# A change to a kernel

A Trainium2 kernel in Tile for eight cores. Each change is traced through the code before it is run; then its result is given, and at the end why.

## The inputs

From the reference program:

~~~python
D_MODEL = 2048
BATCH = 1
SEQ = 512
DEPTH = 1
PLE_DIM = 256
CHUNK = 128
SGU_GROUPS = 8
SGU_GROUP_DIM = 128
SGU_WIDTH = SGU_GROUPS * SGU_GROUP_DIM
SB_HEADS = 8
SB_HEAD_DIM = 128
SB_WIDTH = SB_HEADS * SB_HEAD_DIM
Q_BLOCK = 128
FFN_HIDDEN = ((8 * D_MODEL + 3 * 256 - 1) // (3 * 256)) * 256
EPS = 1e-6
IN_COLS = 2 * SGU_WIDTH + 3 * SB_WIDTH + 2 * D_MODEL
kernel_name = "hybrid_sgu_stickbreaking_block"
_drawn_inputs = setup_float32
def setup_float32(seed: int = 0) -> dict:
    key = jax.random.key(0)
    ks = jax.random.split(key, 20)
    f = jnp.float32
    def nrm(k, shape, fan_in):
        return jax.random.normal(k, shape, f) * (fan_in ** -0.5)
    def gain(k, shape):
        return 1.0 + 0.05 * jax.random.normal(k, shape, f)
    return {
        "x": jax.random.normal(ks[0], (BATCH, SEQ, D_MODEL), f),
        "p": jax.random.normal(ks[1], (DEPTH, BATCH, SEQ, PLE_DIM), f),
        "attn_norm_g": gain(ks[2], (DEPTH, D_MODEL)),
        "w_in": nrm(ks[3], (DEPTH, D_MODEL, IN_COLS), D_MODEL),
        "sgu_norm_g": gain(ks[4], (DEPTH, SGU_GROUPS, SGU_GROUP_DIM)),
        "w_s": nrm(ks[5], (DEPTH, SGU_GROUPS, CHUNK, CHUNK), CHUNK),
        "b_s": 1.0 + 0.1 * jax.random.normal(ks[6], (DEPTH, SGU_GROUPS, CHUNK), f),
        "q_norm_g": gain(ks[7], (DEPTH, SB_HEAD_DIM)),
        "k_norm_g": gain(ks[8], (DEPTH, SB_HEAD_DIM)),
        "w_up_a": nrm(ks[9], (DEPTH, SGU_WIDTH, D_MODEL), SGU_WIDTH),
        "w_up_b": nrm(ks[10], (DEPTH, SB_WIDTH, D_MODEL), SB_WIDTH),
        "w_o": nrm(ks[11], (DEPTH, D_MODEL, D_MODEL), D_MODEL),
        "ffn_norm_g": gain(ks[12], (DEPTH, D_MODEL)),
        "w_ffn_in": nrm(ks[13], (DEPTH, D_MODEL, 2 * FFN_HIDDEN), D_MODEL),
        "w_ffn_out": nrm(ks[14], (DEPTH, FFN_HIDDEN, D_MODEL), FFN_HIDDEN),
        "ple_norm_g": gain(ks[15], (DEPTH, D_MODEL)),
        "w_ple_gate": nrm(ks[16], (DEPTH, D_MODEL, D_MODEL), D_MODEL),
        "w_ple": nrm(ks[17], (DEPTH, PLE_DIM, D_MODEL), PLE_DIM),
    }
def setup_float32(seed=0):
    import zlib
    import numpy as np
    out = dict(_drawn_inputs(seed))
    spreads = {}
    factors = {'sgu_norm_g': 5.143, 'q_norm_g': 7.316, 'k_norm_g': 7.445, 'ple_norm_g': 22.925}
    for name, (base, spread) in spreads.items():
        noise = np.random.default_rng([zlib.crc32(name.encode()), seed]).standard_normal(out[name].shape)
        drawn = base * np.exp(spread * noise) if base else spread * noise
        out[name] = __import__('jax').numpy.asarray(drawn.astype(out[name].dtype))
    for name, factor in factors.items():
        out[name] = (out[name] * factor).astype(out[name].dtype)
    return out
def setup_inputs():
    return {k: jnp.asarray(v).astype(jnp.bfloat16) for k, v in setup_float32(0).items()}
~~~

## The kernel

This version passes the check below.

~~~python
from concourse import bass, mybir
import concourse.tile as tile
BF = mybir.dt.bfloat16
F32 = mybir.dt.float32
AF = mybir.ActivationFunctionType
OP = mybir.AluOpType
GROUPS = [list(range(8))]
ALL = ("core_a", "core_b", "hbm")
EPS = 1e-6
D = 2048
KT = 16
FF = 5632
FL = 704
CH = 256
DEPTH = 4
NB = 6
def input_shard_spec():
    return {
        "w_s": (None, ALL, None, None),
        "b_s": (None, ALL, None),
        "sgu_norm_g": (None, ALL, None),
        "w_up_a": (None, None, ALL),
        "w_up_b": (None, None, ALL),
        "w_o": (None, None, ALL),
        "w_ffn_out": (None, ALL, None),
    }
def kernel(tc, ins, outs):
    nc = tc.nc
    out = outs[0]
    x = ins["x"][0]
    w_in = ins["w_in"][0]
    w_ff = ins["w_ffn_in"][0]
    sp_pid = nc.sync.partition_id()
    ve_pid = nc.vector.partition_id()
    ac_pid = nc.scalar.partition_id()
    from contextlib import ExitStack
    with ExitStack() as es:
        cp = es.enter_context(tc.tile_pool(name="cst", bufs=1))
        wp = es.enter_context(tc.tile_pool(name="wts", bufs=1))
        a8 = es.enter_context(tc.tile_pool(name="a8", bufs=4))
        a4 = es.enter_context(tc.tile_pool(name="a4", bufs=10))
        kp = es.enter_context(tc.tile_pool(name="keep", bufs=1))
        sp = es.enter_context(tc.tile_pool(name="work", bufs=2))
        pm = es.enter_context(tc.tile_pool(name="pm", bufs=NB, space=bass.MemoryType.PSUM))
        pt = es.enter_context(tc.tile_pool(name="pt", bufs=2, space=bass.MemoryType.PSUM))
        def big8(name, shape=None, dt=BF):
            return a8.tile(shape or [128, 4128], dt, name=name, tag="a8")
        def big4(name):
            return a4.tile([128, 2048], BF, name=name, tag="a4")
        def bank(name, dt=F32):
            return pm.tile([128, 512 if dt == F32 else 1024], dt, name=name, tag="pm")
        def tbank(name):
            return pt.tile([128, 1024], BF, name=name, tag="pt")
        ident = cp.tile([128, 128], BF, name="ident")
        ident2 = cp.tile([128, 128], BF, name="ident2")
        identf = cp.tile([128, 128], F32, name="identf")
        tri = cp.tile([128, 128], BF, name="tri")
        nones = cp.tile([128, 128], BF, name="nones")
        onesf = cp.tile([128, 128], F32, name="onesf")
        onec = cp.tile([128, 2], BF, name="onec")
        mask = cp.tile([128, 2, 256], BF, name="mask")
        mhalf = cp.tile([128, 6], F32, name="mhalf")
        for t, v in ((ident, 1.0), (ident2, 2.0), (identf, 1.0)):
            nc.gpsimd.memset(t[:], 0.0)
            nc.gpsimd.affine_select(out=t[:], in_=t[:], compare_op=OP.not_equal, fill=v, base=0,
                                    pattern=[[-1, 128]], channel_multiplier=1)
        nc.gpsimd.memset(mhalf[:], -0.5)
        nc.gpsimd.memset(tri[:], -1.0)
        nc.gpsimd.affine_select(out=tri[:], in_=tri[:], compare_op=OP.is_gt, fill=0.0, base=0,
                                pattern=[[-1, 128]], channel_multiplier=1)
        nc.vector.memset(nones[:], -1.0)
        nc.vector.memset(onesf[:], 1.0)
        nc.vector.memset(onec[:], 1.0)
        nc.gpsimd.memset(mask[:], 1.0)
        nc.gpsimd.affine_select(out=mask[:, 0, :], in_=mask[:, 0, :], compare_op=OP.is_gt, fill=0.0, base=0,
                                pattern=[[1, 256]], channel_multiplier=-1)
        nc.gpsimd.affine_select(out=mask[:, 1, :], in_=mask[:, 1, :], compare_op=OP.is_gt, fill=0.0, base=-128,
                                pattern=[[1, 256]], channel_multiplier=-1)
        gr = cp.tile([64, 128], BF, name="gr")
        grA = cp.tile([16, 128], BF, name="grA")
        nc.vector.memset(gr[:], 0.0)
        nc.scalar.dma_start(out=grA[:], in_=ins["attn_norm_g"][0].rearrange("(k p) -> k p", p=128))
        ws = cp.tile([128, 128], BF, name="ws")
        bB = cp.tile([128, 128], BF, name="bB")
        xt = {}
        loads = []
        ev = {}
        ld = {"t": 2.0, "depth": DEPTH}
        def load(o, i_, nm=None, mb=1.0, half=False):
            b = nc.sync.dma_start(out=o, in_=i_)
            n_ = ld["depth"]
            if len(loads) >= n_:
                tc.add_manual_dep(b.ins, loads[-n_].ins.name,
                                  mybir.DependencyInfo(mybir.DependencyClass.Sync, mybir.DependencyReason.DATA),
                                  reason="bounded loads in flight")
            loads.append(b)
            ld["t"] += mb * (6.2 if half else 3.1)
            if nm:
                ev[nm] = ld["t"] + 1.0
        def load_x(t):
            xt[t] = big4(f"xt{t}")
            load(xt[t][:], x[128 * t:128 * t + 128, :], f"x{t}", 0.5)
        wn = wp.tile([128, KT, 512], BF, name="wn", tag="wA", bufs=1)
        wu = wp.tile([128, KT, 128], BF, name="wu", tag="wu", bufs=1)
        wg = wp.tile([128, KT, 512], BF, name="wg", tag="wB", bufs=1)
        wua, wub = big4("wua"), big4("wub")
        wos = [big4("wo0"), big4("wo1")]
        wo3 = [t[:].rearrange("p (k c) -> p k c", k=8) for t in wos]
        wf = [wp.tile([128, 2, 2 * FL], BF, name=f"wf{i}", tag="wf", bufs=8) for i in range(8)]
        def rows(ap, k0, k1):
            return ap[128 * k0:128 * k1].rearrange("(k p) c -> p k c", p=128)
        wfd = ins["w_ffn_out"][0]
        def load_wg(h):
            for g in range(2):
                load(wg[:, 8 * g:8 * g + 8, 256 * h:256 * h + 256],
                     rows(w_in[:, bass.ds(sp_pid * 256 + 5120 + 2048 * h, 256)], 8 * g, 8 * g + 8), f"wg{h}{g}", 0.5)
        load_x(0)
        load_x(1)
        load_wg(0)
        load_x(2)
        load_x(3)
        for i, nm in enumerate(("ffn_norm_g", "ple_norm_g")):
            nc.sync.dma_start(out=gr[16 * i:16 * i + 16, :], in_=ins[nm][0].rearrange("(k p) -> k p", p=128))
        for i, nm in enumerate(("sgu_norm_g", "q_norm_g", "k_norm_g")):
            nc.sync.dma_start(out=gr[32 + i:33 + i, :], in_=ins[nm][0:1, :] if i else ins[nm][0])
        nc.sync.dma_start(out=ws[:], in_=ins["w_s"][0, 0])
        nc.sync.dma_start(out=bB[:], in_=ins["b_s"][0, 0].partition_broadcast(128))
        load_wg(1)
        for s in range(4):
            for q in range(4):
                load(wn[:, 4 * s:4 * s + 4, 128 * q:128 * q + 128],
                     rows(w_in[:, bass.ds(sp_pid * 128 + 1024 * (q + 1), 128)], 4 * s, 4 * s + 4), f"wn{s}", 0.125, True)
        for h in range(2):
            load(wu[:, 8 * h:8 * h + 8, :], rows(w_in[:, bass.ds(sp_pid * 128, 128)], 8 * h, 8 * h + 8), "wu", 0.25, True)
        xo = cp.tile([128, 4, 256], BF, name="xo")
        for i, w_ in enumerate((wua, wub)):
            load(w_[:].rearrange("p (k c) -> p k c", k=8), rows(ins[("w_up_a", "w_up_b")[i]][0], 0, 8), f"wup{i}", 0.5)
        for h in range(2):
            load(wo3[h], rows(ins["w_o"][0], 8 * h, 8 * h + 8), "wo", 0.5)
        load(xo[:], rows(x[:, bass.ds(sp_pid * 256, 256)], 0, 4), "xo", 0.25)
        for i in range(8):
            load(wf[i][:, :, 0:FL], rows(w_ff[:, bass.ds(sp_pid * FL, FL)], 2 * i, 2 * i + 2), None, 0.35)
            load(wf[i][:, :, FL + 64:2 * FL],
                 rows(w_ff[:, bass.ds(sp_pid * FL + FF, 640)], 2 * i, 2 * i + 2), None, 0.32)
            load(wf[i][:, :, FL:FL + 64],
                 rows(w_ff[:, bass.ds(sp_pid * FL + (FF + 640), 64)], 2 * i, 2 * i + 2), f"wf{i}", 0.07)
        nc.scalar.preload_act_table_set("gelu_apprx_tanh_and_others")
        pg = tbank("pg")
        nc.tensor.transpose(pg[:, 0:16], grA[:], ident[0:16, 0:16])
        gA = cp.tile([128, 16], F32, name="gA")
        nc.vector.tensor_copy(gA[:], pg[:, 0:16])
        gT = cp.tile([128, 64], F32, name="gT")
        gF, gP, gS = gT[:, 0:16], gT[:, 16:32], gT[:, 32:33]
        gqk = cp.tile([128, 1], F32, name="gqk")
        gFo = cp.tile([128, 2], F32, name="gFo")
        wsT = cp.tile([128, 128], BF, name="wsT")
        kT = kp.tile([128, 512], BF, name="kT")
        vA = kp.tile([128, 4, 128], BF, name="vA")
        def rsqrt(ss, n, scale, eps, nm):
            ms = sp.tile([128, n], F32, name="ms_" + nm, tag="ms")
            nc.vector.tensor_scalar(ms[:], ss, scale, eps, OP.mult, OP.add)
            r = sp.tile([128, n], F32, name="r_" + nm, tag="rs", bufs=4)
            nc.gpsimd.tensor_tensor(r[:], ms[:], mhalf[:, 0:n], OP.pow)
            return r
        st = {}
        clk = [0.0]
        free = [NB]
        act_set = ["gelu_apprx_tanh_and_others"]
        lock = []
        def mm(o, l, r, n, start, stop, **kw):
            nc.tensor.matmul(o, l, r, start=start, stop=stop, **kw)
            clk[0] += n * 0.000512
        def tr(o, i_, idn, cost=0.107):
            nc.tensor.transpose(o, i_, idn)
            clk[0] += cost
        def post(nm, lat=0.0):
            ev[nm] = clk[0] + lat
        def acq(n=1):
            while free[0] < n:
                yield lambda: free[0] >= n
            free[0] -= n
        def rel(n=1):
            free[0] += n
        SETS = {AF.Gelu_apprx_tanh: ("gelu_apprx_tanh_and_others",), AF.Exp: ("natural_log_exp_and_others",),
                AF.Ln: ("natural_log_exp_and_others",), AF.Silu: ("silu_and_others",),
                AF.Tanh: ("gelu_apprx_tanh_and_others", "silu_and_others")}
        def tact(o, i_, f, **kw):
            if act_set[0] not in SETS[f]:
                act_set[0] = SETS[f][-1 if "attn1" in ev else 0]
                nc.scalar.preload_act_table_set(act_set[0])
            nc.scalar.activation(o, i_, f, **kw)
        def unlocked():
            while lock:
                yield lambda: not lock
        def when(c):
            if c is None:
                return 0.0
            if isinstance(c, str):
                return ev.get(c)
            if callable(c):
                return 0.0 if c() else None
            return c
        def run(gens):
            live = [[g, None] for g in gens]
            while live:
                best, soon = None, None
                for e in live:
                    w = when(e[1])
                    if w is None:
                        continue
                    if w <= clk[0]:
                        best = e
                        break
                    if soon is None or w < soon:
                        soon = w
                if best is None:
                    assert soon is not None, "nothing can run"
                    clk[0] = soon
                    continue
                try:
                    best[1] = next(best[0])
                except StopIteration:
                    live.remove(best)
        def exchange(dst, src, sem_tag, **pat):
            with tc.collective(replica_groups=GROUPS, shared_outs=[dst], sems=1, stream=sem_tag) as cc:
                inc = cc.remote_dma_broadcast_einops(dst, src, remote_sem=cc.sems[0], **pat)
                cc.wait_inc(cc.sems[0], inc, acquire=[dst])
        def g_x(t):
            c, tt = t // 2, t % 2
            yield f"x{t}"
            if tt == 0:
                st["h", c] = big8(f"hT{c}")[:, 0:4096].rearrange("p (k t) -> p k t", k=KT)
            h3 = st["h", c]
            xx = xt[t]
            s1 = sp.tile([128, 1], F32, name=f"s1{t}", tag="s1")
            s2 = sp.tile([128, 2], F32, name=f"s2{t}", tag="s2")
            jk = [sp.tile([128, 1024], BF, name=f"jk{t}{h}", tag="f512", bufs=4) for h in range(2)]
            nc.scalar.activation(jk[0][:], xx[:, 0:1024], AF.Square, accum_out=s2[:, 0:1])
            if t == 0:
                nc.vector.scalar_tensor_tensor(jk[1][:], xx[:, 1024:2048], 1.0, xx[:, 1024:2048],
                                               OP.mult, OP.mult, accum_out=s2[:, 1:2])
            else:
                nc.scalar.activation(jk[1][:], xx[:, 1024:2048], AF.Square, accum_out=s2[:, 1:2])
                yield clk[0] + 2.5
            nc.vector.tensor_add(s1[:], s2[:, 0:1], s2[:, 1:2])
            r = rsqrt(s1[:], 1, 1.0 / D, EPS, f"x{t}")
            nc.vector.tensor_scalar(xx[:], xx[:], r[:, 0:1], None, OP.mult)
            yield clk[0] + (3.5 if t == 0 else 2.0)
            for g in range(2):
                pb = tbank(f"px{t}{g}")
                p3 = pb[:].rearrange("p (k t) -> p k t", k=8)
                for k in range(8):
                    kk = 8 * g + k
                    tr(p3[:, k, :], xx[:, 128 * kk:128 * kk + 128], ident[:])
                if g and t in (0, 2):
                    for k in range(8):
                        nc.scalar.mul(h3[:, 8 + k, 128 * tt:128 * tt + 128], p3[:, k, :], gA[:, 8 + k:9 + k])
                else:
                    nc.vector.tensor_tensor(h3[:, 8 * g:8 * g + 8, 128 * tt:128 * tt + 128], p3,
                                            gA[:, 8 * g:8 * g + 8].unsqueeze(2).to_broadcast([128, 8, 128]), OP.mult)
                if g == 0:
                    yield None
            post(f"h{t}", 1.3)
        def g_ws():
            yield ev["x3"] + 3.0
            pw = tbank("pw")
            nc.tensor.transpose(pw[:, 0:128], ws[:], ident[:])
            nc.tensor.transpose(pw[:, 128:192], gr[:], ident[0:64, 0:64])
            nc.vector.tensor_copy(gT[:], pw[:, 128:192])
            nc.vector.scalar_tensor_tensor(gqk[:], gT[:, 33:34], 128.0 ** -0.5, gT[:, 34:35], OP.mult, OP.mult)
            nc.vector.tensor_scalar(gFo[:], gF[:, bass.ds(ve_pid * 2, 2)], 0.5, None, OP.mult)
            nc.vector.tensor_copy(wsT[:], pw[:, 0:128])
            nc.gpsimd.affine_select(out=wsT[:], in_=wsT[:], compare_op=OP.is_ge, fill=0.0, base=0,
                                    pattern=[[1, 128]], channel_multiplier=-1)
        def g_nat(c):
            yield f"h{2 * c}"
            yield f"h{2 * c + 1}"
            yield "wn0"
            yield from acq(2)
            h3 = st["h", c]
            pss = [bank(f"pn{2 * c + tt}") for tt in range(2)]
            for s in range(4):
                yield f"wn{s}"
                for tt in range(2):
                    for k in range(4 * s, 4 * s + 4):
                        mm(pss[tt][:], h3[:, k, 128 * tt:128 * tt + 128], wn[:, k, :], 512, k == 0, k == KT - 1)
                    yield None
            qT = sp.tile([128, 256], BF, name=f"qT{c}", tag="k2", bufs=6)
            st["qT", c] = qT
            vns, qk = [], []
            yield from unlocked()
            s6 = sp.tile([128, 2, 3], F32, name=f"s6{c}", tag="s3")
            vgs = []
            for tt in range(2):
                t = 2 * c + tt
                ps = pss[tt]
                vg = sp.tile([128, 128], F32, name=f"vg{t}", tag="f256", bufs=4)
                jq = sp.tile([128, 128], BF, name=f"jq{t}", tag="jq")
                jv = sp.tile([128, 128], BF, name=f"jv{t}", tag="jv")
                tact(vg[:], ps[:, 0:128], AF.Gelu_apprx_tanh)
                nc.scalar.activation(jq[:], ps[:, 128:256], AF.Square, accum_out=s6[:, tt, 1:2])
                nc.scalar.activation(jq[:], ps[:, 256:384], AF.Square, accum_out=s6[:, tt, 2:3])
                nc.vector.scalar_tensor_tensor(jv[:], vg[:], 1.0, vg[:], OP.mult, OP.mult, accum_out=s6[:, tt, 0:1])
                nc.scalar.copy(vA[:, t, :], ps[:, 384:512])
                vgs.append(vg)
            r = rsqrt(s6[:].rearrange("p a b -> p (a b)"), 6, 1.0 / 128, EPS, f"n{c}")
            yield clk[0] + 3.0
            for tt in range(2):
                t = 2 * c + tt
                qkn = sp.tile([128, 2, 128], BF, name=f"qkn{t}", tag="qn")
                nc.vector.tensor_tensor(qkn[:], pss[tt][:, 128:384].rearrange("p (a b) -> p a b", a=2),
                                        r[:, 3 * tt + 1:3 * tt + 3].unsqueeze(2).to_broadcast([128, 2, 128]), OP.mult)
                qk.append((qkn[:, 0, :], qkn[:, 1, :]))
            for tt in range(2):
                vn = sp.tile([128, 128], BF, name=f"vn{2 * c + tt}", tag="vn")
                nc.vector.tensor_scalar(vn[:], vgs[tt][:], r[:, 3 * tt:3 * tt + 1], None, OP.mult)
                vns.append(vn)
            rel(2)
            st["vn", c] = vns
            post(f"vn{c}", 1.8)
            yield clk[0] + 1.2
            for tt in range(2):
                t = 2 * c + tt
                pb = tbank(f"pq{t}")
                tr(pb[:, 0:128], qk[tt][0], ident[:])
                tr(pb[:, 128:256], qk[tt][1], ident[:])
                nc.vector.tensor_scalar(qT[:, 128 * tt:128 * tt + 128], pb[:, 0:128], gqk[:, 0:1], None, OP.mult)
                nc.scalar.copy(kT[:, 128 * t:128 * t + 128], pb[:, 128:256])
            post(f"qk{c}", 0.7)
        def g_u(c):
            yield f"h{2 * c}"
            yield f"h{2 * c + 1}"
            yield "wu"
            yield from acq(1)
            h3 = st["h", c]
            ps = bank(f"pu{c}")
            for k in range(KT):
                mm(ps[:, 0:256], wu[:, k, :], h3[:, k, :], 256, k == 0, k == KT - 1)
                if k == 7:
                    yield None
            yield from unlocked()
            uT = sp.tile([128, 256], F32, name=f"uT{c}", tag="f256", bufs=4)
            tact(uT[:], ps[:, 0:256], AF.Gelu_apprx_tanh)
            yield f"vn{c}"
            ya = sp.tile([128, 256], BF, name=f"ya{c}", tag="k2", bufs=6)
            for tt in range(2):
                sl = slice(128 * tt, 128 * tt + 128)
                sl2 = slice(256 + 128 * tt, 256 + 128 * tt + 128)
                mm(ps[:, sl2], st["vn", c][tt][:], wsT[:], 128, True, True)
                m1 = sp.tile([128, 128], F32, name=f"mx{c}{tt}", tag="dg")
                nc.vector.scalar_tensor_tensor(m1[:], ps[:, sl2], gS, bB[:], OP.mult, OP.add)
                nc.vector.tensor_tensor(ya[:, sl], m1[:], uT[:, sl], OP.mult)
            rel(1)
            yaT = big4(f"yaT{c}")
            st["yaT", c] = yaT
            exchange(yaT[:].rearrange("p (r t) -> p r t", r=8), ya[:], f"a{c}", repeat="R p t -> S p R t")
            post(f"ya{c}", 6.0)
        def g_g(c, i):
            early = c == 0 and i == 0
            yield f"h{2 * c}"
            if not early:
                yield f"h{2 * c + 1}"
            yield f"wg{i}0"
            if ("tg", c) not in st:
                st["tg", c] = kp.tile([128, 4, 256], BF, name=f"tg{c}", tag="tg", bufs=2)
            tg = st["tg", c]
            h3 = st["h", c]
            yield from acq(1)
            ps = bank(f"pgg{c}{i}")
            p3 = ps[:].rearrange("p (a t) -> p a t", a=2)
            for t0, t1 in (((0, 128), (128, 256)) if early else ((0, 256),)):
                if t0:
                    yield f"h{2 * c + 1}"
                for a in range(2):
                    m = 2 * i + a
                    for k in range(KT):
                        if k == 8:
                            yield f"wg{i}1"
                        mm(p3[:, a, t0:t1], wg[:, k, 128 * m:128 * m + 128], h3[:, k, t0:t1], t1 - t0,
                           k == 0, k == KT - 1)
                    yield None
            yield from unlocked()
            tact(tg[:, 2 * i:2 * i + 2, :], p3, AF.Tanh, scale=0.5)
            rel(1)
            post(f"tg{c}{i}", 1.0)
        def g_attn(c):
            for cc_ in range(c + 1):
                yield f"qk{cc_}"
            yield from acq(c + 3)
            yield from unlocked()
            lock.append(c)
            qT = st["qT", c]
            order = list(reversed(range(c + 1)))
            sps, lbs, pzs, azs = {}, {}, {}, {}
            for p in order:
                pzs[p] = bank(f"pz{c}{p}")
                for j in range(2):
                    kb = 2 * p + j
                    mm(pzs[p][:, 256 * j:256 * j + 256], kT[:, 128 * kb:128 * kb + 128], qT[:], 256, True, True)
            for p in order:
                azs[p] = sp.tile([128, 512], F32, name=f"az{c}{p}", tag="f512", bufs=4)
                nc.scalar.activation(azs[p][:], pzs[p][:], AF.Abs)
                tact(azs[p][:], azs[p][:], AF.Exp, scale=-1.0)
                tact(azs[p][:], azs[p][:], AF.Ln, bias=1.0)
            yield clk[0] + 2.6
            for p in order:
                s_ = sp.tile([128, 512], BF, name=f"sp{c}{p}", tag="k1", bufs=8)
                nc.vector.scalar_tensor_tensor(s_[:], pzs[p][:], 0.0, azs[p][:], OP.max, OP.add)
                if p == c:
                    nc.vector.tensor_tensor(s_[:], s_[:], mask[:].rearrange("p a t -> p (a t)"), OP.mult)
                lb = sp.tile([128, 512], F32, name=f"lb{c}{p}", tag="f512", bufs=4)
                nc.vector.scalar_tensor_tensor(lb[:], pzs[p][:], 0.0, azs[p][:], OP.min, OP.subtract)
                sps[p] = s_
                lbs[p] = lb
            yield clk[0] + 1.6
            po = bank(f"po{c}")
            nkb = 2 * (c + 1)
            ws_ = {}
            for p in order:
                pc = bank(f"pc{c}{p}")
                for j in range(2):
                    kb = 2 * p + j
                    o = pc[:, 256 * j:256 * j + 256]
                    rest = list(range(kb + 1, nkb))
                    mm(o, tri[:], sps[p][:, 256 * j:256 * j + 256], 256, True, len(rest) == 0)
                    for n, kk in enumerate(rest):
                        mm(o, nones[:], sps[kk // 2][:, 256 * (kk % 2):256 * (kk % 2) + 256], 256,
                           False, n == len(rest) - 1)
                lb = lbs[p]
                nc.vector.tensor_tensor(lb[:], pc[:], lb[:], OP.add)
                w_ = sp.tile([128, 512], BF, name=f"w{c}{p}", tag="k1", bufs=8)
                tact(w_[:], lb[:], AF.Exp)
                if p == c:
                    nc.vector.tensor_tensor(w_[:], w_[:], mask[:].rearrange("p a t -> p (a t)"), OP.mult)
                ws_[p] = w_
                if p:
                    yield clk[0] + 0.8
            lock.clear()
            post(f"attn{c}")
            yield clk[0] + 2.0
            for p in order:
                for j in range(2):
                    kb = 2 * p + j
                    mm(po[:, 0:256], vA[:, kb, :], ws_[p][:, 256 * j:256 * j + 256], 256,
                       p == c and j == 0, p == 0 and j == 1)
            yb = sp.tile([128, 256], BF, name=f"yb{c}", tag="k2", bufs=6)
            nc.vector.tensor_copy(yb[:], po[:, 0:256])
            rel(c + 3)
            ybT = big4(f"ybT{c}")
            st["ybT", c] = ybT
            exchange(ybT[:].rearrange("p (r t) -> p r t", r=8), yb[:], f"b{c}", repeat="R p t -> S p R t")
            post(f"yb{c}", 5.0)
        def g_s3(c):
            yield f"ya{c}"
            yield "wup0"
            yield from acq(3)
            mg = sp.tile([128, 512], BF, name=f"mg{c}", tag="k1", bufs=8)
            ms = []
            for i in range(2):
                if i:
                    yield "wup1"
                    yield f"yb{c}"
                pa = bank(f"pup{c}{i}")
                pas = [pa[:, 0:256], pa[:, 256:512] if i == 0 else bank(f"puq{c}")[:, 0:256]]
                w3 = (wua, wub)[i][:].rearrange("p (k c) -> p k c", k=8)
                y = st[("yaT", "ybT")[i], c]
                for m in range(2):
                    for k in range(8):
                        mm(pas[m], w3[:, k, 128 * m:128 * m + 128],
                           y[:, 256 * k:256 * k + 256], 256, k == 0, k == 7)
                    if m == 0 and i == 0:
                        yield None
                yield f"tg{c}{i}"
                tg = st["tg", c]
                mi = sp.tile([128, 512], F32, name=f"m{c}{i}", tag="f512", bufs=4)
                if i == 0:
                    nc.vector.scalar_tensor_tensor(mi[:].rearrange("p (a t) -> p a t", a=2), tg[:, 0:2, :], 1.0,
                                                   pa[:].rearrange("p (a t) -> p a t", a=2), OP.add, OP.mult)
                else:
                    for m in range(2):
                        sl = slice(256 * m, 256 * m + 256)
                        nc.vector.scalar_tensor_tensor(mi[:, sl], tg[:, 2 + m, :], 1.0, pas[m], OP.add, OP.mult)
                        nc.vector.tensor_add(mg[:, sl], mi[:, sl], ms[0][:, sl])
                ms.append(mi)
                rel(1 + i)
            mT = big8(f"mT{c}")
            st["mT", c] = mT
            exchange(mT[:, 0:4096].rearrange("p (r t) -> p r t", r=8), mg[:], f"m{c}", repeat="R p t -> S p R t")
            post(f"m{c}", 6.0)
        def g_s4(c):
            yield f"m{c}"
            yield "wo"
            yield "xo"
            yield from acq(2)
            mT = st["mT", c]
            pm_ = [bank(f"px1{c}{m}") for m in range(2)]
            xs = kp.tile([128, 516], BF, name=f"xs{c}")
            sq = sp.tile([128, 512], BF, name=f"sq{c}", tag="k1", bufs=8)
            for m in range(2):
                sl = slice(256 * m, 256 * m + 256)
                for k in range(KT):
                    mm(pm_[m][:, 0:256], wo3[k // 8][:, k % 8, 128 * m:128 * m + 128],
                       mT[:, 256 * k:256 * k + 256], 256, k == 0, False)
                for tt in range(2):
                    mm(pm_[m][:, 128 * tt:128 * tt + 128],
                       xo[:, 2 * c + tt, 128 * m:128 * m + 128], ident2[:], 128, False, tt == 1)
                nc.scalar.activation(sq[:, sl], pm_[m][:, 0:256], AF.Square, scale=0.5)
                nc.vector.tensor_scalar(xs[:, sl], pm_[m][:, 0:256], gFo[:, m:m + 1], None, OP.mult)
            yield clk[0] + 0.5
            pss = pm_[0][:, 256:260]
            for tt in range(2):
                for m in range(2):
                    mm(pss[:, tt:tt + 1], sq[:, 256 * m + 128 * tt:256 * m + 128 * tt + 128],
                       onec[:, 0:1], 1, m == 0, m == 1)
            nc.vector.tensor_copy(xs[:, 512:514], pss[:, 0:2])
            nc.vector.tensor_tensor(xs[:, 514:516], pss[:, 0:2], xs[:, 512:514], OP.subtract)
            xr = sp.tile([128, 8, 2, 32], BF, name=f"xr{c}", tag="k1", bufs=8)
            for m in range(2):
                nc.vector.tensor_scalar(xr[:, :, m, :], pm_[m][:, 0:256].rearrange("p (s t) -> p s t", s=8), 0.5, None,
                                        OP.mult)
            rel(2)
            x1 = big8(f"x1{c}")
            st["x1", c] = x1
            exchange(x1[:].rearrange("p (r t) -> p r t", r=8), xs[:], f"x{c}", repeat="R p t -> S p R t")
            xown = kp.tile([128, 8, 2, 32], BF, name=f"xown{c}")
            st["xown", c] = xown
            exchange(xown[:].rearrange("p r i t -> p r (i t)"), xr[:].rearrange("p s i t -> p s (i t)"), f"w{c}",
                     rearrange="R p S f -> S p R f")
            post(f"x1{c}", 5.5)
        def g_s5(c):
            yield f"x1{c}"
            x1 = st["x1", c]
            x3 = x1[:].rearrange("p (r t) -> p r t", r=8)
            ss = sp.tile([128, 2], F32, name=f"ss{c}", tag="ssx")
            nc.vector.tensor_reduce(ss[:], x3[:, :, 512:516].rearrange("p r (h t) -> p t r h", h=2),
                                    mybir.AxisListType.XY, OP.add)
            r = rsqrt(ss[:], 2, 1.0 / D, EPS, f"f{c}")
            dgs = []
            for tt in range(2):
                dg = sp.tile([128, 128], F32, name=f"dg{c}{tt}", tag="dg")
                nc.vector.tensor_scalar(dg[:], identf[:], r[:, tt:tt + 1], None, OP.mult)
                dgs.append(dg)
            act = kp.tile([128, 6, 256], BF, name=f"act{c}")
            st["act", c] = act
            post(f"rs{c}", 2.5)
            yield "wf7"
            def ff(o, col):
                for k in range(KT):
                    mm(o, wf[k // 2][:, k % 2, col:col + 128],
                       x3[:, k // 2, 256 * (k % 2):256 * (k % 2) + 256], 256, k == 0, k == KT - 1)
            for i in range(6):
                yield from acq(1)
                ps = bank(f"pf{c}{i}")
                tm = sp.tile([128, 512], F32, name=f"tm{c}{i}", tag="f512", bufs=4)
                sg = sp.tile([128, 256], F32, name=f"sg{c}{i}", tag="f256", bufs=4)
                if i < 5:
                    ff(ps[:, 0:256], 128 * i)
                    yield None
                    ff(ps[:, 256:512], 768 + 128 * i)
                else:
                    ff(ps[:, 0:256], 640)
                if i == 0:
                    yield f"rs{c}"
                    yield from acq(1)
                    prb = bank(f"prb{c}")
                    rB = sp.tile([128, 256], F32, name=f"rB{c}", tag="rB", bufs=1)
                    for tt in range(2):
                        mm(prb[:, 128 * tt:128 * tt + 128], onesf[:], dgs[tt][:], 512, True, True)
                    nc.vector.tensor_copy(rB[:], prb[:, 0:256])
                    rel(1)
                yield from unlocked()
                if i < 5:
                    nc.vector.tensor_tensor(tm[:].rearrange("p (a t) -> p a t", a=2),
                                            ps[:].rearrange("p (a t) -> p a t", a=2),
                                            rB[:].unsqueeze(1).to_broadcast([128, 2, 256]), OP.mult)
                    tact(sg[:], tm[:, 0:256], AF.Silu)
                    nc.vector.tensor_tensor(act[:, i, :], sg[:], tm[:, 256:512], OP.mult)
                else:
                    nc.vector.tensor_tensor(tm[:, 0:256], ps[:, 0:256], rB[:], OP.mult)
                    tact(sg[0:64, :], tm[0:64, 0:256], AF.Silu)
                    nc.vector.tensor_tensor(act[0:64, 5, :], sg[0:64, :], tm[64:128, 0:256], OP.mult)
                rel(1)
                yield None
            post(f"act{c}", 1.6)
            post(f"s5{c}")
        def g_wfo():
            yield "nat1"
            ld["depth"] = 3
            ta = wp.tile([128, 4, D], BF, name="wfo0", tag="wA", bufs=1)
            tb = wp.tile([128, 4, D], BF, name="wfo1", tag="wB", bufs=1)
            st["wfo1"] = tb
            for i in range(4):
                for h in range(2):
                    load(ta[:, i, 1024 * h:1024 * h + 1024], wfd[128 * i:128 * i + 128, 1024 * h:1024 * h + 1024])
            for h in range(2):
                load(tb[:, 0, 1024 * h:1024 * h + 1024], wfd[512:640, 1024 * h:1024 * h + 1024])
            load(tb[0:64, 1, :], wfd[640:704, :])
            st["wfo"] = [ta[:, k, :] for k in range(4)] + [tb[:, 0, :], tb[0:64, 1, :]]
            post("wfo")
        def g_s6(c):
            yield "wfo"
            yield f"s5{c}"
            act = st["act", c]
            part = big8(f"part{c}")
            r4 = big8(f"r4{c}")
            st["r4", c] = r4
            for h in range(2):
                p4 = part[:, 2048 * h:2048 * h + 2048].rearrange("p (s m t) -> p s m t", s=8, m=8)
                for q in range(4):
                    mm_ = 4 * h + q
                    yield from acq(1)
                    ps = bank(f"po{c}{mm_}")
                    if mm_ == 0:
                        for a in range(2):
                            for k in range(5):
                                mm(ps[:, 256 * a:256 * a + 256], st["wfo"][k][:, 128 * a:128 * a + 128],
                                   act[:, k, :], 256, k == 0, False)
                            if a == 0:
                                mm(ps[:, 0:256], st["wfo"][5][:, 0:128], act[0:64, 5, :], 256, False, True)
                        mm(ps[:, 256:512], st["wfo"][5][:, 128:256], act[0:64, 5, :], 256, False, True)
                    else:
                        for a in range(2):
                            m = 2 * mm_ + a
                            for k in range(6):
                                mm(ps[:, 256 * a:256 * a + 256], st["wfo"][k][:, 128 * m:128 * m + 128],
                                   act[0:64 if k == 5 else 128, k, :], 256, k == 0, k == 5)
                    for a in range(2):
                        src = ps[:, 256 * a:256 * a + 256].rearrange("p (s t) -> p s t", s=8)
                        (nc.scalar.copy if a else nc.vector.tensor_copy)(p4[:, :, 2 * q + a, :], src)
                    rel(1)
                    yield None
                exchange(r4[:, 2048 * h:2048 * h + 2048].rearrange("p (r f) -> p r f", r=8),
                         part[:, 2048 * h:2048 * h + 2048].rearrange("p (s f) -> p s f", s=8), f"f{c}{h}",
                         rearrange="R p S f -> S p R f")
                post(f"r4{c}{h}", 3.5)
            post(f"s6{c}")
        def g_gate(part):
            slots = []
            if part == 0:
                yield "ple_ld"
                slots = [big4(f"wgt{i}")[:] for i in range(8)]
                tb = st["wfo1"]
                slots += [tb[:, 2, :], tb[:, 3, :]]
                slots.append(wp.tile([128, 2048], BF, name="wgt10", tag="wu", bufs=1)[:])
            elif part == 1:
                yield "s50"
                t = big8("wgt11")
                slots = [t[:, 0:2048], t[:, 2048:4096]]
            else:
                yield "s51"
                slots = [wp.tile([128, 2, 2 * FL], BF, name=f"wgt{13 + i}", tag="wf", bufs=8)[:].rearrange(
                    "p a b -> p (a b)")[:, 0:2048] for i in range(3)]
            cols = st.setdefault("wgt", [])
            for sl in slots:
                j, h = len(cols) // 4, len(cols) % 4
                v = sl.rearrange("p (k c) -> p k c", k=4)
                for q in range(2):
                    load(v[:, 2 * q:2 * q + 2, :], rows(ins["w_ple_gate"][0][:, 512 * j:512 * j + 512],
                                                        4 * h + 2 * q, 4 * h + 2 * q + 2))
                cols.append(v)
                yield clk[0] + 1.0
            post(f"gate{part}", 8.0)
        def g_ple():
            yield "px11"
            wpl = []
            for k in range(2):
                t = big4(f"wple{k}")
                for h in range(2):
                    load(t[:, 1024 * h:1024 * h + 1024],
                         ins["w_ple"][0][128 * k:128 * k + 128, 1024 * h:1024 * h + 1024])
                wpl.append(t)
            pns = []
            for c in range(2):
                pn = sp.tile([32, 256], BF, name=f"pn{c}", tag="pn")
                nc.sync.dma_start(out=pn[:], in_=ins["p"][0, 0][bass.ds(sp_pid * 32 + CH * c, 32), :])
                pns.append(pn)
            post("ple_ld")
            yield clk[0] + 12.0
            for c in range(2):
                pn = pns[c]
                pb = tbank(f"pp{c}")
                for k in range(2):
                    tr(pb[:, 32 * k:32 * k + 32], pn[:, 128 * k:128 * k + 128], ident[0:32, 0:32])
                pT = sp.tile([128, 64], BF, name=f"pT{c}", tag="pT")
                nc.scalar.copy(pT[:], pb[:, 0:64])
                yield clk[0] + 1.0
                yield from acq(1)
                ps = bank(f"pple{c}")
                for k in range(2):
                    for j in range(4):
                        mm(ps[32 * j:32 * j + 32, :], pT[:, 32 * k:32 * k + 32],
                           wpl[k][:, 512 * j:512 * j + 512], 128, k == 0, k == 1, tile_position=(0, 32 * j))
                plh = kp.tile([128, 512], F32, name=f"plh{c}", tag="tg", bufs=2)
                nc.scalar.mul(plh[:], ps[:], 0.5)
                rel(1)
                st["plh", c] = plh
        r6 = []
        def g_s7(c):
            yield f"r4{c}0"
            yield "gate2"
            r4 = st["r4", c]
            plh = st["plh", c]
            if not r6:
                r6.extend(big4(f"r6{n}") for n in range(2))
            xg = sp.tile([128, 512], BF, name=f"xg{c}", tag="k1", bufs=8)
            sq = sp.tile([128, 512], BF, name=f"sq7{c}", tag="k1", bufs=8)
            x2T = sp.tile([128, 512], BF, name=f"x2T{c}", tag="k1", bufs=8)
            xw = st["xown", c][:].rearrange("p r i t -> p (r i t)")
            yield from acq(4)
            px = bank(f"px2{c}")
            pgs = [bank(f"pg7{c}{n}") for n in range(2)]
            pn_ = bank(f"pn7{c}")
            def total(h):
                hs = slice(256 * h, 256 * h + 256)
                for r_ in range(8):
                    mm(px[:, hs], ident[:], r4[:, 2048 * h + 256 * r_:2048 * h + 256 * r_ + 256], 256, r_ == 0, False)
                mm(px[:, hs], ident[:], xw[:, hs], 256, False, True)
                nc.vector.tensor_tensor(xg[:, hs].rearrange("p (k t) -> p k t", k=8),
                                        px[:, hs].rearrange("p (k t) -> p k t", k=8),
                                        gP[:, 8 * h:8 * h + 8].unsqueeze(2).to_broadcast([128, 8, 32]), OP.mult)
                nc.scalar.activation(sq[:, hs], px[:, hs], AF.Square)
                nc.scalar.copy(x2T[:, hs], px[:, hs])
            def gate(h, n):
                for k in range(8 * h, 8 * h + 8):
                    for j in range(4):
                        mm(pgs[n][32 * j:32 * j + 32, 0:256], xg[:, 32 * k:32 * k + 32],
                           st["wgt"][4 * j + k // 4][:, k % 4, 256 * n:256 * n + 256], 64, k == 0, k == KT - 1,
                           tile_position=(0, 32 * j))
            def squares(h):
                for k in range(8 * h, 8 * h + 8):
                    for j in range(4):
                        mm(px[32 * j:32 * j + 32, h:h + 1], sq[:, 32 * k:32 * k + 32], onec[:, 0:1], 8,
                           k == 8 * h, k == 8 * h + 7, tile_position=(0, 32 * j))
            def back(h):
                for kk in range(4):
                    for j in (2 * h, 2 * h + 1):
                        k = 4 * j + kk
                        mm(pn_[32 * j:32 * j + 32, 128 * kk:128 * kk + 128], x2T[:, 32 * k:32 * k + 32],
                           ident[:], 32, True, True, tile_position=(0, 32 * j))
            total(0)
            yield clk[0] + 0.9
            gate(0, 0)
            yield None
            gate(0, 1)
            squares(0)
            back(0)
            base = sp.tile([128, 512], F32, name=f"base{c}", tag="f512", bufs=4)
            ms = sp.tile([128, 2], F32, name=f"ms7{c}", tag="s2")
            nc.vector.tensor_scalar(ms[:, 0:1], px[:, 0:1], 4.0 / D, 4.0 * EPS, OP.mult, OP.add)
            nc.vector.tensor_tensor(base[0:64, :], pn_[0:64, :], plh[0:64, :], OP.add)
            yield f"r4{c}1"
            total(1)
            yield clk[0] + 0.7
            squares(1)
            nc.vector.scalar_tensor_tensor(ms[:, 1:2], px[:, 1:2], 4.0 / D, ms[:, 0:1], OP.mult, OP.add)
            rh = sp.tile([128, 1], F32, name=f"rh{c}", tag="rs", bufs=4)
            nc.gpsimd.tensor_tensor(rh[:], ms[:, 1:2], mhalf[:, 0:1], OP.pow)
            back(1)
            nc.vector.tensor_tensor(base[64:128, :], pn_[64:128, :], plh[64:128, :], OP.add)
            th = sp.tile([128, 512], F32, name=f"th{c}", tag="f512", bufs=4)
            fin = sp.tile([128, 512], BF, name=f"fin{c}", tag="k1", bufs=8)
            for n in range(2):
                gate(1, n)
                hs = slice(256 * n, 256 * n + 256)
                tact(th[:, hs], pgs[n][:, 0:256], AF.Tanh, scale=rh[:, 0:1])
                nc.vector.tensor_tensor(th[:, hs], th[:, hs], plh[:, hs], OP.mult)
                nc.vector.tensor_tensor(fin[:, hs], th[:, hs], base[:, hs], OP.add)
                r3 = r6[n][:].rearrange("p (r n) -> p r n", r=8)
                exchange(r3, fin[:, hs], f"o{c}{n}", repeat="R p n -> S p R n")
                for j in range(4):
                    nc.sync.dma_start(
                        out=out[0, CH * c:CH * c + CH, 512 * j + 256 * n:512 * j + 256 * n + 256].rearrange(
                            "(r t) n -> t r n", t=32),
                        in_=r3[32 * j:32 * j + 32, :, :])
                yield None
            rel(4)
        def after(gen, nm, lat=0.0):
            yield from gen
            post(nm, lat)
        E_ = mybir.EngineType
        clk[0] = 4.0
        with tc.manual_schedule(engines={E_.PE, E_.Activation, E_.DVE}):
            run([g_x(0), g_x(1), g_x(2), g_x(3), g_ws(), after(g_nat(0), "nat0"), g_u(0), g_attn(0),
                 g_s3(0), g_s4(0), g_g(0, 0), g_g(0, 1), after(g_nat(1), "nat1"), after(g_wfo(), "-"), g_u(1),
                 g_attn(1), g_s3(1), after(g_s4(1), "px11"), g_g(1, 0), g_g(1, 1), g_ple(),
                 g_gate(0), g_s5(0), g_gate(1), g_s6(0), g_s5(1), g_gate(2), g_s6(1), g_s7(0), g_s7(1)])
~~~

## The check

Each version is built for the chip and then run in the instruction-level simulator with its race detector on. The run must end, and the outputs must be finite and agree with the reference within bounds. A version can fail by a data race, a semaphore race, a deadlock, NaN or inf, wrong values, a read of memory that it has not written, or a refusal by the build. The simulator fills memory that was never written with NaN and refuses most reads of bytes that still belong to an earlier tile. Tile gives a tile its slot at its first write; tiles of one tag take their slots in the order in which the code first writes them, while other ready work may be reordered; a deadlock over slots is found when the kernel is built. The race detector takes semaphore waits and drains, with what follows from them, as order. Queue order serves between TensorE's matmuls and transposes, except in the row-tile case below; on another engine it does not order a compute instruction's write after an earlier compute instruction's read, whatever the distance. It also counts as data races, when nothing orders them, two engines on one PSUM bank and 32-partition quadrant, reads included; two matmuls from different row tiles of one tiling mode into one bank and quadrant; and two Pool instructions in which different Q7 cores both read or both write the same 16 partitions, the cores being counted from each operand's start partition. A wait on an engine's compute instruction covers its earlier compute instructions. Most reads of SBUF or PSUM bytes last written under another tensor's name are refused, padding included.

## Change 1, to the kernel above

~~~diff
--- before.py
+++ after.py
@@ -541,6 +541,7 @@
                 nc.vector.tensor_scalar(dg[:], identf[:], r[:, tt:tt + 1], None, OP.mult)
                 dgs.append(dg)
             act = kp.tile([128, 6, 256], BF, name=f"act{c}")
+            nc.vector.memset(act[64:128, 5, :], 0.0)
             st["act", c] = act
             post(f"rs{c}", 2.5)
             yield "wf7"
@@ -589,13 +590,14 @@
             ta = wp.tile([128, 4, D], BF, name="wfo0", tag="wA", bufs=1)
             tb = wp.tile([128, 4, D], BF, name="wfo1", tag="wB", bufs=1)
             st["wfo1"] = tb
+            nc.vector.memset(tb[64:128, 1, :], 0.0)
             for i in range(4):
                 for h in range(2):
                     load(ta[:, i, 1024 * h:1024 * h + 1024], wfd[128 * i:128 * i + 128, 1024 * h:1024 * h + 1024])
             for h in range(2):
                 load(tb[:, 0, 1024 * h:1024 * h + 1024], wfd[512:640, 1024 * h:1024 * h + 1024])
             load(tb[0:64, 1, :], wfd[640:704, :])
-            st["wfo"] = [ta[:, k, :] for k in range(4)] + [tb[:, 0, :], tb[0:64, 1, :]]
+            st["wfo"] = [ta[:, k, :] for k in range(4)] + [tb[:, 0, :], tb[:, 1, :]]
             post("wfo")
         def g_s6(c):
             yield "wfo"
@@ -616,14 +618,14 @@
                                 mm(ps[:, 256 * a:256 * a + 256], st["wfo"][k][:, 128 * a:128 * a + 128],
                                    act[:, k, :], 256, k == 0, False)
                             if a == 0:
-                                mm(ps[:, 0:256], st["wfo"][5][:, 0:128], act[0:64, 5, :], 256, False, True)
-                        mm(ps[:, 256:512], st["wfo"][5][:, 128:256], act[0:64, 5, :], 256, False, True)
+                                mm(ps[:, 0:256], st["wfo"][5][:, 0:128], act[:, 5, :], 256, False, True)
+                        mm(ps[:, 256:512], st["wfo"][5][:, 128:256], act[:, 5, :], 256, False, True)
                     else:
                         for a in range(2):
                             m = 2 * mm_ + a
                             for k in range(6):
                                 mm(ps[:, 256 * a:256 * a + 256], st["wfo"][k][:, 128 * m:128 * m + 128],
-                                   act[0:64 if k == 5 else 128, k, :], 256, k == 0, k == 5)
+                                   act[:, k, :], 256, k == 0, k == 5)
                     for a in range(2):
                         src = ps[:, 256 * a:256 * a + 256].rearrange("p (s t) -> p s t", s=8)
                         (nc.scalar.copy if a else nc.vector.tensor_copy)(p4[:, :, 2 * q + a, :], src)
@@ -648,6 +650,7 @@
                 slots = [t[:, 0:2048], t[:, 2048:4096]]
             else:
                 yield "s51"
+                ld["depth"] = 6
                 slots = [wp.tile([128, 2, 2 * FL], BF, name=f"wgt{13 + i}", tag="wf", bufs=8)[:].rearrange(
                     "p a b -> p (a b)")[:, 0:2048] for i in range(3)]
             cols = st.setdefault("wgt", [])
@@ -702,6 +705,8 @@
             plh = st["plh", c]
             if not r6:
                 r6.extend(big4(f"r6{n}") for n in range(2))
+                r6.extend([r6[n // 2][:, 1024 * (n % 2):1024 * (n % 2) + 1024] for n in range(4)])
+                del r6[0:2]
             xg = sp.tile([128, 512], BF, name=f"xg{c}", tag="k1", bufs=8)
             sq = sp.tile([128, 512], BF, name=f"sq7{c}", tag="k1", bufs=8)
             x2T = sp.tile([128, 512], BF, name=f"x2T{c}", tag="k1", bufs=8)
@@ -749,6 +754,7 @@
             nc.vector.tensor_scalar(ms[:, 0:1], px[:, 0:1], 4.0 / D, 4.0 * EPS, OP.mult, OP.add)
             nc.vector.tensor_tensor(base[0:64, :], pn_[0:64, :], plh[0:64, :], OP.add)
             yield f"r4{c}1"
+            yield "s61"
             total(1)
             yield clk[0] + 0.7
             squares(1)
@@ -759,19 +765,17 @@
             nc.vector.tensor_tensor(base[64:128, :], pn_[64:128, :], plh[64:128, :], OP.add)
             th = sp.tile([128, 512], F32, name=f"th{c}", tag="f512", bufs=4)
             fin = sp.tile([128, 512], BF, name=f"fin{c}", tag="k1", bufs=8)
-            for n in range(2):
-                gate(1, n)
-                hs = slice(256 * n, 256 * n + 256)
-                tact(th[:, hs], pgs[n][:, 0:256], AF.Tanh, scale=rh[:, 0:1])
+            for n in range(4):
+                if n % 2 == 0:
+                    gate(1, n // 2)
+                hs = slice(128 * n, 128 * n + 128)
+                tact(th[:, hs], pgs[n // 2][:, 128 * (n % 2):128 * (n % 2) + 128], AF.Tanh, scale=rh[:, 0:1])
                 nc.vector.tensor_tensor(th[:, hs], th[:, hs], plh[:, hs], OP.mult)
                 nc.vector.tensor_tensor(fin[:, hs], th[:, hs], base[:, hs], OP.add)
-                r3 = r6[n][:].rearrange("p (r n) -> p r n", r=8)
+                r3 = r6[n].rearrange("p (r n) -> p r n", r=8)
                 exchange(r3, fin[:, hs], f"o{c}{n}", repeat="R p n -> S p R n")
-                for j in range(4):
-                    nc.sync.dma_start(
-                        out=out[0, CH * c:CH * c + CH, 512 * j + 256 * n:512 * j + 256 * n + 256].rearrange(
-                            "(r t) n -> t r n", t=32),
-                        in_=r3[32 * j:32 * j + 32, :, :])
+                ov = out[0, CH * c:CH * c + CH, :].rearrange("(r t) (j n) -> j t r n", t=32, j=4)
+                nc.sync.dma_start(out=ov[:, :, :, hs], in_=r3.rearrange("(j t) r n -> j t r n", j=4))
                 yield None
             rel(4)
         def after(gen, nm, lat=0.0):
@@ -783,4 +787,4 @@
             run([g_x(0), g_x(1), g_x(2), g_x(3), g_ws(), after(g_nat(0), "nat0"), g_u(0), g_attn(0),
                  g_s3(0), g_s4(0), g_g(0, 0), g_g(0, 1), after(g_nat(1), "nat1"), after(g_wfo(), "-"), g_u(1),
                  g_attn(1), g_s3(1), after(g_s4(1), "px11"), g_g(1, 0), g_g(1, 1), g_ple(),
-                 g_gate(0), g_s5(0), g_gate(1), g_s6(0), g_s5(1), g_gate(2), g_s6(1), g_s7(0), g_s7(1)])
+                 g_gate(0), g_s5(0), g_gate(1), g_s6(0), g_s5(1), g_gate(2), g_s7(0), g_s6(1), g_s7(1)])
~~~

### Trace

1. The diff, hunk by hunk.
 - `g_s5`: VectorE memset of `act[64:128, 5, :]` (keep pool, own name).
 - `g_wfo`: VectorE memset of `tb[64:128, 1, :]`, with `tb` on tag `wB`, bufs=1; `st["wfo"][5]` widens to 128 partitions.
 - `g_s6`: the k=5 matmuls take 128 rows.
 - `g_gate(2)`: `ld["depth"] = 6`.
 - `g_s7`: `r6` becomes four 1024-column views over two a4 tiles; a `yield "s61"` is added; the tail is cut into four 128-column pieces, each with one output DMA in place of four.
 - `run`: `g_s7(0)` goes ahead of `g_s6(1)`.

2. `act` memset. Who writes row block 5? The memset writes partitions 64..127, and `act[0:64, 5, :]` comes from the SiLU product. The two are disjoint, both on VectorE, and the tile is new under its own name. Start partition 64 is legal. The k=5 matmul then adds 64 rows of 0 × 0. This closes.

3. `tb` memset, contents. Rows 64..127 of column block 1 are zero and rows 0..63 come from `load(tb[0:64, 1, :], ...)`. All 128 rows are written before `g_s6` reads them, so no NaN arises here.

4. `tb` memset, slot. `wg` holds tag `wB` with bufs=1. The memset is the first write of `tb`, so it needs the slot that `wg` gives up after its last reader, and `g_g(1, 0)` and `g_g(1, 1)` read `wg`. Formerly the first write was a DMA issued from sync, so only sync waited. Now VectorE waits, and VectorE is in `tc.manual_schedule(engines={E_.PE, E_.Activation, E_.DVE})`, so its stream keeps the emitted order. Are all `wg` matmuls emitted before the memset? If not, does PE need later VectorE work first? The generator clock must be run.

5. Load events: x0 4.55, x1 6.1, x2 10.75, x3 12.3, wg11 15.4; `wn0`..`wn3` 18.5, 21.6, 24.7, 27.8; `wu` 30.9. Costs: one (s, tt) slice of `g_nat` is 4 × 0.262 = 1.05; half an `a` in `g_g` is 8 × 0.131 = 1.05, so a whole `g_g` is 4.2.
 - h0 is near 11.1, h1 15.1, h2 19.2, h3 23.0.
 - `g_g(0, 0)` finishes near 18.9. `g_nat(0)` outranks `g_g(0, 1)` and takes wn0..wn2 to 26.9, then wn3 to 31.1. `g_g(0, 1)` fills gaps and ends near 35.3.
 - `g_nat(1)` stands before `g_g(1, 0)` and `g_g(1, 1)` in the list, so its eight slices go first, 35.3 to 44.9, with `g_attn(0)` in between.

6. Near 44.9 `g_nat(1)` yields 3.0. `g_u(1)` takes one bank; `g_attn(0)` finishes with `rel(3)` near 46.2; `g_s3(0)` takes three and runs its first part to 48.3. `g_nat(1)` then writes `vn`, releases two and yields to 49.5. The second half of `g_u(1)` runs to 49.35. `g_g(1, 0)` gets its first eight matmuls, to 50.4. `g_nat(1)` ends at about 50.8 and posts `nat1`. `after(g_wfo(), "-")` is next in rank, so the memset is emitted there. At that moment `g_g(1, 0)` is a quarter done and `g_g(1, 1)` has not begun. The estimate can shift by a microsecond, but 8.4 of `wg` work cannot fit in that gap.

7. After the memset in VectorE's stream come:
 - `g_u(1)`: `m1` and `ya`, the readers of bank `pu1`;
 - `g_s3(0)`, second part: the reads of `pup01` and `puq0`;
 - `g_attn(1)`: `s_` and `lb`.

 Every one stays behind the memset until `wg` is released.

8. Can PE still reach the last `wg` matmul? `g_s3(0)` takes PE to about 54.1 and releases its banks in the bookkeeping. `g_attn(1)` acquires 4 near 54.1, emits its four `pz` matmuls and yields 2.6. `g_g(1, 0)` finishes its matmuls near 56.8, but its Tanh waits on `lock`. `g_g(1, 1)` starts with the last counted bank. Physically, `pu1`, `pup01` and `puq0` still wait for blocked VectorE readers; `pgg10` waits for a Tanh emitted after `g_attn(1)` unlocks; `pz11` and `pz10` are live. That is 6 of NB = 6 `pm` slots, so the bank of `g_g(1, 1)` finds none.

9. A second path, without bank counting: `g_attn(1)` emits `mm(o, tri[:], sps[p]...)` near 59.9, when `g_g(1, 1)` still has its last eight matmuls to emit. PE keeps that order, so these matmuls sit behind one that reads `s_`, which VectorE writes only after the memset. The cycle is: memset, release of `wg`, the end of `g_g(1, 1)`, `s_` or a bank read on VectorE, memset. The engines are independent instruction streams (the Trainium skill, architecture page) and the order is fixed, so nothing breaks it.

10. `ld["depth"] = 6` only moves the manual dependency from `loads[-3]` to `loads[-6]`, on the same issuing queue. Closes.

11. `g_s7(0)` ahead of `g_s6(1)`: it holds 4 banks while waiting on `s61`; `g_s6(1)` needs 1 at a time and 2 remain. `s61` is posted by `g_s6(1)`, which needs `wfo` and `s51` only. No cycle here.

12. Quarter pieces: `r6[n]` is 1024 = 8 × 128 columns, n = 0 to 3 cover the halves of two tiles, `hs` runs 0:128 to 384:512, and `pgs[n // 2]` offsets are 0 and 128. Output columns 512j + 128n match the former mapping.

13. The single output DMA has the SBUF source viewed as `"(j t) r n -> j t r n"`, whose second dim steps partitions. The Trainium skill's DMA page says such a non-leading partition step builds and runs but mis-addresses on the chip. Whether the builder folds (j, t) or the simulator reads it flat is not printed. This is a possible later fault.

14. Ranking: the slot cycle through `wB` is found while the kernel is built, before any value exists, and follows from the emitted order. The partition-stepping source is second and uncertain. The forecast is a deadlock, with VectorE's memset of `tb` waiting for matmuls that wait for VectorE.

Verdict before the run: it deadlocks (chance of passing: 5 in 100).

### Result

The version deadlocked.

~~~text
concourse.bass_interp.DeadlockException: Deadlock detected!
Tile x11_1206 (needed by I-1208, InstRemoteDMABroadcastHostgenTriggerAnt from kernel.py::225) is waiting for a slot of tag 'a8' of pool 'a8' (bufs=4); all of that tag's slots are held by hT1_307, mT0_777, mT1_1054, x10_999.
Tile wfo1_818 (needed by I-819, InstMemset from kernel.py::593) is waiting for a slot of tag 'wB' of pool 'wts' (bufs=1); all of that tag's slots are held by wg_162.
If the tiles on a line above must be live at the same time, raise bufs= for their tag or give some of them another tag.
Core 0, ins I-834, InstTensorScalarPtr from kernel.py::351 deadlocked waiting for instruction I-819, InstMemset from kernel.py::593 to start in instruction I-834
Core 0, ins I-835, InstTensorTensor from kernel.py::352 deadlocked waiting for instruction I-834, InstTensorScalarPtr from kernel.py::351 to complete in instruction I-835
Core 0, ins I-836, InstMatmult from kernel.py::171 deadlocked waiting for instruction I-834, InstTensorScalarPtr from kernel.py::351 to complete in instruction I-836
Core 0, ins I-838, InstTensorScalarPtr from kernel.py::351 deadlocked waiting for instruction I-836, InstMatmult from kernel.py::171 to complete in instruction I-838
Core 0, ins I-838, InstTensorScalarPtr from kernel.py::351 deadlocked waiting for instruction I-835, InstTensorTensor from kernel.py::352 to start in instruction I-838
Core 0, ins I-838, InstTensorScalarPtr from kernel.py::351 deadlocked waiting for instruction I-834, InstTensorScalarPtr from kernel.py::351 to start in instruction I-838
Core 0, ins I-839, InstTensorTensor from kernel.py::352 deadlocked waiting for instruction I-838, InstTensorScalarPtr from kernel.py::351 to complete in instruction I-839
Core 0, ins I-844, InstRemoteDMABroadcastHostgenTriggerAnt from kernel.py::226 deadlocked waiting for instruction I-835, InstTensorTensor from kernel.py::352 to complete in instruction I-844
[cut]
~~~

## Trying a fix

Steps 4 to 9 found this fault: I-819, the VectorE memset, needs wfo1_818 in tag 'wB', held by wg_162, and I-834 stays behind it. The repair must emit that memset after the last `wg` matmul; `g_s6(0)`, its first reader, can wait for `tg10` and `tg11`.

~~~diff
--- before.py
+++ after.py
@@ -591,5 +591,4 @@
             tb = wp.tile([128, 4, D], BF, name="wfo1", tag="wB", bufs=1)
             st["wfo1"] = tb
-            nc.vector.memset(tb[64:128, 1, :], 0.0)
             for i in range(4):
                 for h in range(2):
@@ -604,4 +603,8 @@
             yield f"s5{c}"
             act = st["act", c]
+            if c == 0:
+                yield "tg10"
+                yield "tg11"
+                nc.vector.memset(st["wfo1"][64:128, 1, :], 0.0)
             part = big8(f"part{c}")
             r4 = big8(f"r4{c}")
~~~

Both `tg` events are posted after the last `wg` matmul is emitted, so the memset waits only on earlier work, and sync again makes the first write of `tb`. `g_s6(0)` emits the zeros before its k=5 matmuls. Neither event depends on `g_s6(0)`, so no new wait cycle arises. The main risk is a second fault hidden so far: the output DMA whose SBUF source steps partitions in its second dim, or the four-piece exchanges. Chance of passing: 73 in 100.

The patched version was refused by the build.

~~~text
ValueError: Unable to balance aps with more than 3 dims for APs out and r60_1934 with shapes [4, 32, 8, 128] and [4, 32, 8, 128]; aps [[512, 4], [2048, 32], [65536, 8], [1, 128]] and [[65536, 4], [2048, 32], [128, 8], [1, 128]]
Generated at kernel.py:781
ant_traceback:   File "test.py", line 546, in test_kernel
_ret = kernel(tc, ins, outs)
File "kernel.py", line 790, in kernel
run([g_x(0), g_x(1), g_x(2), g_x(3), g_ws(), after(g_nat(0), "nat0"), g_u(0), g_attn(0),
File "kernel.py", line 221, in run
best[1] = next(best[0])
File "kernel.py", line 781, in g_s7
nc.sync.dma_start(out=ov[:, :, :, hs], in_=r3.rearrange("(j t) r n -> j t r n", j=4))
[cut]
~~~

### A second try, on top of the first

The first try's deadlock no longer shows; a build refusal that it hid does. The message, cut at its end, names kernel.py:781, `nc.sync.dma_start(out=ov[:, :, :, hs], ...)`: both sides have shape [4, 32, 8, 128] and more than 3 dims cannot be balanced. On the `out` side the steps are 512, 2048, 65536 and 1. Successive `j` are 512 apart and the 32 values of `t` span 32 x 2048, so `j` and `t` do not fold, nor does any other pair; the source fold of `j` and `t` cannot help. Change 1 set this off by merging four DMAs into one. A repair must take one dim out. A loop over `j` costs four DMAs, one over `r` eight, and slicing `r3` by 32 partitions also removes the second partition dim that step 13 doubted. The quarter pieces stay.

~~~diff
--- before.py
+++ after.py
@@ -779,5 +779,6 @@
                 exchange(r3, fin[:, hs], f"o{c}{n}", repeat="R p n -> S p R n")
                 ov = out[0, CH * c:CH * c + CH, :].rearrange("(r t) (j n) -> j t r n", t=32, j=4)
-                nc.sync.dma_start(out=ov[:, :, :, hs], in_=r3.rearrange("(j t) r n -> j t r n", j=4))
+                for j in range(4):
+                    nc.sync.dma_start(out=ov[j, :, :, hs], in_=r3[32 * j:32 * j + 32, :, :])
                 yield None
             rel(4)
~~~

Each DMA now has the three dims [32, 8, 128] on both sides, as the passing kernel had with 256 columns, and column 512j + 128n matches the piece. The four pieces make 32 output DMAs, twice the original count. What remains is whether the eight `o` exchanges, the moved `g_s7(0)` or the depth of 6 hide a slot cycle or race; the slot order gives no sign of one. Chance of passing: 80 in 100.

The patched version passed the check.

The run confirms that the build accepts the patched version and the simulator passes it; it was not run on a chip. The patch cures both faults but gives up the single output DMA per piece and the early memset. Steps 4 to 9 did not all hold: steps 8 and 9 take paths that do not close the cycle. The first try's "must" is too strong: the memset had only to hold back nothing that a `wg` matmul needs. "nor does any other pair" is false: on `out`, `r` placed outside `t` folds (65536 = 32 x 2048), though not in the written order.

## Why change 1 failed

On an engine in `tc.manual_schedule` the emitted order is fixed, so an instruction that waits for a slot holds everything after it. No reader of the tile that still has the slot may depend on anything held behind that instruction; the plain way is to emit every such reader before it. Before the change the first write of `tb` was a load on sync, which is outside `manual_schedule`, and VectorE had nothing to wait for.

The second fault has its own rule, stated by the build: it cannot balance the two sides of a DMA with more than 3 dims. Before the change each output DMA took one `j` and kept three dims.

On a chip. The build stops while the instructions are being ordered, so no program exists and nothing reaches a chip.

The trace in hindsight. Step 4 raised the deciding question. Step 6 answered it rightly in that `wg` matmuls come after the memset, and the first bullet of step 7 names instructions that the message shows blocked, though `ya` reads `m1` and not the bank. The load events of step 5 agree with the code, but its end of the `wn3` slices, 31.1, does not: the clock gives 30.1.

Step 6 has a false order: after its eighth slice `g_nat(1)` yields None, and `g_attn(0)` and `g_s3(0)`, which stand ahead of it in the list, go first. Its wait of 3.0 therefore starts later, and `nat1` comes after the second part of `g_s3(0)`. The message shows this: `mT0_777`, made at the end of `g_s3(0)`, is numbered before `wfo1_818`. So the second bullet of step 7 is false, and step 8 is false in counting `pup01` and `puq0` as blocked: four `pm` slots are held, not six, and the bank of `g_g(1, 1)` finds one.

Stepped through the code, the clock also has `g_g(1, 0)` three quarters done at the memset, not a quarter. It puts the last `wg` matmul near 61.0, before the `tri` matmuls near 61.5, so the path of step 9 is not the one that closes the cycle. The link on PE is I-836, the second `sl2` matmul of `g_u(1)`, which waits for the `m1` read of its bank, has the last `wg` matmuls behind it, and which no step names. The `a8` line of the message, `x11_1206`, is likely a consequence: its writer is an exchange later in the stalled chain.

Step 13 doubted the right line but for another reason. The build refused that DMA for its four dims, and the printed source steps show `j` and `t` not folded. Whether the second partition dim mis-addresses was not tested, and the patched version no longer has it. Step 12 holds: the patched version keeps its column mapping and passed.

To carry over. When a new compute instruction on a manually ordered engine becomes the first write of a tile in a bufs=1 tag, check that every reader of the tag's previous tile is emitted before it, on all the ordered engines, or at least needs nothing that is held behind it. When several DMAs are merged into one, count on each side the dims that it cannot fold away.
